# Scaling the u projection straight out of PSUM on VectorE, in place of a ScalarE copy and a VectorE multiply

A Trainium2 kernel in raw Bass, reviewed for correctness before it was run.

## The reference

~~~python
import math
import jax, jax.numpy as jnp
from jax import lax
import numpy as np
D_MODEL = 2048
BATCH = 1
SEQ = 512
DEPTH = 1
CHUNK = 64
Q_BLOCK = 128
EPS = 1e-6
ATT_HEADS = 8
ATT_KV_HEADS = 2
HEAD_DIM = 128
ATT_WIDTH = ATT_HEADS * HEAD_DIM
KV_WIDTH = ATT_KV_HEADS * HEAD_DIM
IDX_HEADS = 16
IDX_DIM = 64
INDEX_TOPK = 256
ROPE_THETA = 500000.0
ROPE_FRACTION = 4
SSM_GROUP_CH = 16
SSM_GROUPS = 32
SSM_WIDTH = SSM_GROUPS * SSM_GROUP_CH
SSM_STATE = 64
DT_MIN = 0.001
DT_MAX = 0.1
N_BRANCH = 2
SPLITS = (ATT_WIDTH, KV_WIDTH, KV_WIDTH, ATT_WIDTH,
          IDX_HEADS * IDX_DIM, IDX_DIM, IDX_HEADS,
          SSM_WIDTH, SSM_WIDTH,
          N_BRANCH * D_MODEL)
IN_WIDTH = sum(SPLITS)
kernel_name = "hybrid_dsa_s5_gated_merge"
def rms_norm(x, g):
    xf = x.astype(jnp.float32)
    y = xf * lax.rsqrt(jnp.mean(xf * xf, axis=-1, keepdims=True) + EPS)
    return (y * g.astype(jnp.float32)).astype(x.dtype)
def partial_rotary(x, positions):
    rd = x.shape[-1] // ROPE_FRACTION
    half = rd // 2
    inv_freq = jnp.exp(-math.log(ROPE_THETA) * jnp.arange(half, dtype=jnp.float32) * (2.0 / rd))
    ang = positions.astype(jnp.float32)[..., None] * inv_freq
    cos = jnp.cos(ang)[:, :, None, :]
    sin = jnp.sin(ang)[:, :, None, :]
    xf = x.astype(jnp.float32)
    x1, x2 = xf[..., :half], xf[..., half:rd]
    rot = jnp.concatenate([x1 * cos - x2 * sin, x2 * cos + x1 * sin], axis=-1).astype(x.dtype)
    return jnp.concatenate([rot, x[..., rd:]], axis=-1)
def dsa_attention(q, k, v, q_idx, k_idx, w_idx):
    b, l = q.shape[:2]
    n_blk = l // Q_BLOCK
    topk = min(INDEX_TOPK, l // 4)
    grp = ATT_HEADS // ATT_KV_HEADS
    key_chunk = jnp.arange(l) // CHUNK
    def to_blocks(a):
        a = a.reshape((b, n_blk, Q_BLOCK) + a.shape[2:])
        return jnp.moveaxis(a, 1, 0)
    q_blocks = to_blocks(q.reshape(b, l, ATT_KV_HEADS, grp, HEAD_DIM))
    qi_blocks = to_blocks(q_idx)
    w_blocks = to_blocks(w_idx)
    gather = jax.vmap(lambda src, ids: src[ids])
    def one_block(args):
        q_blk, qi_blk, w_blk, blk = args
        q_chunk = (blk * Q_BLOCK + jnp.arange(Q_BLOCK)) // CHUNK
        admissible = key_chunk[None, :] <= q_chunk[:, None]
        logits = jnp.einsum("bqhd,bsd->bqhs", qi_blk, k_idx) * (IDX_DIM ** -0.5)
        score = jnp.einsum("bqhs,bqh->bqs", jax.nn.relu(logits), w_blk).astype(jnp.float32)
        score = jnp.where(admissible[None], score, -jnp.inf)
        _, sel = lax.top_k(score, topk)
        valid = (sel // CHUNK) <= q_chunk[None, :, None]
        k_sel = gather(k, sel)
        v_sel = gather(v, sel)
        s = jnp.einsum("bqhgd,bqkhd->bqhgk", q_blk, k_sel).astype(jnp.float32) * (HEAD_DIM ** -0.5)
        s = jnp.where(valid[:, :, None, None, :], s, -jnp.inf)
        p = jax.nn.softmax(s, axis=-1).astype(v.dtype)
        return jnp.einsum("bqhgk,bqkhd->bqhgd", p, v_sel)
    out = lax.map(one_block, (q_blocks, qi_blocks, w_blocks, jnp.arange(n_blk)))
    return jnp.moveaxis(out, 0, 1).reshape(b, l, ATT_WIDTH)
def s5_combine(e1, e2):
    a1r, a1i, b1r, b1i = e1
    a2r, a2i, b2r, b2i = e2
    return (a2r * a1r - a2i * a1i,
            a2r * a1i + a2i * a1r,
            a2r * b1r - a2i * b1i + b2r,
            a2r * b1i + a2i * b1r + b2i)
def s5_ssm(u, a_re, a_im, log_dt, b_re, b_im, c_re, c_im, d_skip):
    bsz, l = u.shape[:2]
    ug = u.reshape(bsz, l, SSM_GROUPS, SSM_GROUP_CH).astype(jnp.float32)
    dt = jnp.exp(log_dt.astype(jnp.float32))[:, None]
    ar = a_re.astype(jnp.float32)
    ai = a_im.astype(jnp.float32)
    mag = jnp.exp(ar * dt)
    lb_re = mag * jnp.cos(ai * dt)
    lb_im = mag * jnp.sin(ai * dt)
    den = ar * ar + ai * ai
    coef_re = ((lb_re - 1.0) * ar + lb_im * ai) / den
    coef_im = (lb_im * ar - (lb_re - 1.0) * ai) / den
    br = b_re.astype(jnp.float32)
    bi = b_im.astype(jnp.float32)
    bb_re = coef_re[..., None] * br - coef_im[..., None] * bi
    bb_im = coef_re[..., None] * bi + coef_im[..., None] * br
    bu_re = jnp.einsum("blgc,gpc->blgp", ug, bb_re)
    bu_im = jnp.einsum("blgc,gpc->blgp", ug, bb_im)
    a_full_re = jnp.broadcast_to(lb_re, bu_re.shape)
    a_full_im = jnp.broadcast_to(lb_im, bu_im.shape)
    _, _, x_re, x_im = lax.associative_scan(s5_combine, (a_full_re, a_full_im, bu_re, bu_im), axis=1)
    y = (jnp.einsum("blgp,gcp->blgc", x_re, c_re.astype(jnp.float32))
         - jnp.einsum("blgp,gcp->blgc", x_im, c_im.astype(jnp.float32))
         + d_skip.astype(jnp.float32) * ug)
    return y.reshape(bsz, l, SSM_WIDTH).astype(u.dtype)
def hybrid_layer(x, positions, g_norm, w_in, b_merge, a_re, a_im, log_dt, ssm_b_re, ssm_b_im,
                 ssm_c_re, ssm_c_im, ssm_d, w_glu, b_glu, w_att_out, w_ssm_out, w_out):
    bsz, l, _ = x.shape
    h = rms_norm(x, g_norm)
    proj = h @ w_in
    offsets = np.cumsum(SPLITS)[:-1].tolist()
    q, k, v, att_gate, q_idx, k_idx, w_idx, u, ssm_gate, merge = jnp.split(proj, offsets, axis=-1)
    q = partial_rotary(q.reshape(bsz, l, ATT_HEADS, HEAD_DIM), positions)
    k = partial_rotary(k.reshape(bsz, l, ATT_KV_HEADS, HEAD_DIM), positions)
    v = v.reshape(bsz, l, ATT_KV_HEADS, HEAD_DIM)
    q_idx = partial_rotary(q_idx.reshape(bsz, l, IDX_HEADS, IDX_DIM), positions)
    k_idx = partial_rotary(k_idx.reshape(bsz, l, 1, IDX_DIM), positions)[:, :, 0]
    w_idx = w_idx * (IDX_HEADS ** -0.5)
    att = dsa_attention(q, k, v, q_idx, k_idx, w_idx)
    y_a = (att * jax.nn.silu(att_gate)) @ w_att_out
    s = jax.nn.gelu(s5_ssm(u, a_re, a_im, log_dt, ssm_b_re, ssm_b_im, ssm_c_re, ssm_c_im, ssm_d))
    s = s * jax.nn.sigmoid(s @ w_glu + b_glu)
    y_b = (s * jax.nn.silu(ssm_gate)) @ w_ssm_out
    gates = jax.nn.sigmoid(merge + b_merge).reshape(bsz, l, N_BRANCH, D_MODEL)
    mixed = gates[:, :, 0] * y_a + gates[:, :, 1] * y_b
    return x + mixed @ w_out
def setup_inputs(seed: int = 0) -> dict:
    key = jax.random.key(seed)
    ks = jax.random.split(key, 20)
    f32 = jnp.float32
    def nrm(k, shape, scale):
        return jax.random.normal(k, shape, f32) * scale
    x = jax.random.normal(ks[0], (BATCH, SEQ, D_MODEL), f32)
    offset = jax.random.randint(ks[1], (BATCH, 1), 0, 4096, dtype=jnp.int32)
    positions = offset + jnp.arange(SEQ, dtype=jnp.int32)[None, :]
    g_norm = 1.0 + nrm(ks[2], (DEPTH, D_MODEL), 0.01)
    w_in = nrm(ks[3], (DEPTH, D_MODEL, IN_WIDTH), D_MODEL ** -0.5)
    b_merge = nrm(ks[4], (DEPTH, N_BRANCH * D_MODEL), 0.01)
    a_re = -0.5 + nrm(ks[5], (DEPTH, SSM_GROUPS, SSM_STATE), 0.01)
    a_im = (math.pi * jnp.arange(SSM_STATE, dtype=f32))[None, None, :] + nrm(ks[6], (DEPTH, SSM_GROUPS, SSM_STATE), 0.01)
    log_dt = jax.random.uniform(ks[7], (DEPTH, SSM_GROUPS), f32, math.log(DT_MIN), math.log(DT_MAX))
    ssm_b_re = nrm(ks[8], (DEPTH, SSM_GROUPS, SSM_STATE, SSM_GROUP_CH), (2 * SSM_GROUP_CH) ** -0.5)
    ssm_b_im = nrm(ks[9], (DEPTH, SSM_GROUPS, SSM_STATE, SSM_GROUP_CH), (2 * SSM_GROUP_CH) ** -0.5)
    ssm_c_re = nrm(ks[10], (DEPTH, SSM_GROUPS, SSM_GROUP_CH, SSM_STATE), SSM_STATE ** -0.5)
    ssm_c_im = nrm(ks[11], (DEPTH, SSM_GROUPS, SSM_GROUP_CH, SSM_STATE), SSM_STATE ** -0.5)
    ssm_d = nrm(ks[12], (DEPTH, SSM_GROUPS, SSM_GROUP_CH), 1.0)
    w_glu = nrm(ks[13], (DEPTH, SSM_WIDTH, SSM_WIDTH), SSM_WIDTH ** -0.5)
    b_glu = nrm(ks[14], (DEPTH, SSM_WIDTH), 0.01)
    w_att_out = nrm(ks[15], (DEPTH, ATT_WIDTH, D_MODEL), ATT_WIDTH ** -0.5)
    w_ssm_out = nrm(ks[16], (DEPTH, SSM_WIDTH, D_MODEL), SSM_WIDTH ** -0.5)
    w_out = nrm(ks[17], (DEPTH, D_MODEL, D_MODEL), D_MODEL ** -0.5)
    g_final = 1.0 + nrm(ks[18], (D_MODEL,), 0.01)
    return {"x": x, "positions": positions, "g_norm": g_norm, "w_in": w_in, "b_merge": b_merge,
            "a_re": a_re, "a_im": a_im, "log_dt": log_dt, "ssm_b_re": ssm_b_re, "ssm_b_im": ssm_b_im,
            "ssm_c_re": ssm_c_re, "ssm_c_im": ssm_c_im, "ssm_d": ssm_d, "w_glu": w_glu, "b_glu": b_glu,
            "w_att_out": w_att_out, "w_ssm_out": w_ssm_out, "w_out": w_out, "g_final": g_final}
def reference(x, positions, g_norm, w_in, b_merge, a_re, a_im, log_dt, ssm_b_re, ssm_b_im,
              ssm_c_re, ssm_c_im, ssm_d, w_glu, b_glu, w_att_out, w_ssm_out, w_out, g_final):
    for i in range(DEPTH):
        x = hybrid_layer(x, positions, g_norm[i], w_in[i], b_merge[i], a_re[i], a_im[i], log_dt[i],
                         ssm_b_re[i], ssm_b_im[i], ssm_c_re[i], ssm_c_im[i], ssm_d[i], w_glu[i], b_glu[i],
                         w_att_out[i], w_ssm_out[i], w_out[i])
    return rms_norm(x, g_final)
_drawn_inputs = setup_inputs
def setup_inputs(seed=0):
    import zlib
    import numpy as np
    out = dict(_drawn_inputs(seed))
    spreads = {}
    factors = {'g_norm': 8.0,
     'b_merge': 42.529,
     'a_re': 64.0,
     'a_im': 48.168,
     'log_dt': 49.48,
     'ssm_b_re': 64.0,
     'ssm_b_im': 64.0,
     'ssm_c_re': 64.0,
     'ssm_c_im': 64.0,
     'b_glu': 64.0,
     'g_final': 32.297}
    for name, (base, spread) in spreads.items():
        noise = np.random.default_rng([zlib.crc32(name.encode()), seed]).standard_normal(out[name].shape)
        drawn = base * np.exp(spread * noise) if base else spread * noise
        out[name] = __import__('jax').numpy.asarray(drawn.astype(out[name].dtype))
    for name, factor in factors.items():
        out[name] = (out[name] * factor).astype(out[name].dtype)
    return out
~~~

## The kernel before

This version passed the check below.

Parts that the change does not touch are left out, as marked.

~~~python
from contextlib import ExitStack
import concourse.bass as bass
import numpy as np
from concourse import mybir
F32 = mybir.dt.float32
F32R = mybir.dt.float32r
I32 = mybir.dt.int32
ALU = mybir.AluOpType
ACT = mybir.ActivationFunctionType
AX_X = mybir.AxisListType.X
P = 128
SEQ = 512
D = 2048
TOK = SEQ // P
KD = D // P
EPS = 1e-6
HEADS, KV_HEADS, HD = 8, 2, 128
ATT_W, KV_W = HEADS * HD, KV_HEADS * HD
IDX_HEADS, IDX_DIM, TOPK, CHUNK = 16, 64, 128, 64
THETA = 500000.0
GROUPS, GCH, STATE = 32, 16, 64
SSM_W = GROUPS * GCH
PAIRS = GROUPS // 2
QUADS = PAIRS // 4
WIDTHS = (ATT_W, KV_W, KV_W, ATT_W, IDX_HEADS * IDX_DIM, IDX_DIM, IDX_HEADS, SSM_W, SSM_W, 2 * D)
COL_Q, COL_K, COL_V, COL_AG, COL_QI, COL_KI, COL_WI, COL_U, COL_SG, COL_MERGE = (
    int(c) for c in np.cumsum((0,) + WIDTHS[:-1]))
W_BLOCKS = ((COL_QI, 8), (COL_K, 2), (COL_V, 2), (COL_Q, 8), (COL_AG, 8), (COL_U, 4), (COL_SG, 4), (COL_MERGE, 32))
W_TILE = {col + P * i: n for n, (col, i) in enumerate((c, i) for c, m in W_BLOCKS for i in range(m))}
HALF = D // 2
UNIT = 2048
SLOTS = 3
REPLACED = -3.4e38
MASKED = -3.0e38
TOOK_BELOW = -3.2e38
ROUND = 1.5 * 2.0 ** 23
PI = float(np.pi)
INV_2PI = float(1.0 / (2.0 * np.pi))
TILES = PAIRS // 2
HALVES = SEQ // 2
BASE = 16
X_CHUNKS = ((0, 1), (1, 2), (2, 4), (4, 8), (8, 12), (12, 14), (14, 15), (15, 16))
SEGMENTS = [("kidx", 1, 1), ("qidx", 8, 1), ("k", 2, 1), ("v", 2, 1), ("q", 8, 1), ("attgate", 8, 1), ("u", 4, 1),
            ("attout", 8, 2), ("merge0", 16, 1), ("ssmgate", 4, 1), ("glu", 1, 4), ("merge1_first", 2, 1),
            ("ssmout", 4, 4), ("merge1", 14, 1), ("out", 0, 1)]
EARLY = 2
HALF_K = KD // 2
MERGE_ORDER = [0, 1, HALF_K, HALF_K + 1] + [k + HALF_K * i for k in range(2, HALF_K) for i in range(2)]
RING = 4 * SLOTS
RING_START = 6
SUM_STEPS = 32
PER_UNIT = {name: k for name, _, k in SEGMENTS}
# ... lines 53 to 57 left out
ITEMS_PER_UNIT = 4
LAG = 4
EARLY_ITEMS = 2
WARM = 4
KEY_FIRST = 4
POOL_UNITS = (23, 24)
ATT_STEPS = {("attgate", 6): range(0, 5), ("attgate", 7): range(5, 10),
# ... lines 65 to 108 left out
def hybrid_kernel(nc, x, positions, b_re, b_im, c_re, c_im, w_glu, w_att_out, w_ssm_out, w_out, g_final,
# ... lines 110 to 116 left out
    w_sums = nc.dram_tensor("w_sums", (2, HALF_K, P, 4, 512), F32).ap()
    with ExitStack() as ctx:
# ... lines 119 to 126 left out
        KB = 1024
# ... lines 128 to 227 left out
        nc.alloc_sbuf_tensor("arena", [P, (cursor[0] - nc.sbuf_base) // 4], F32)
        wide = [ctx.enter_context(nc.psum_tensor(f"banks{2 * i}", [P, 2, 512], F32)) for i in range(4)]
        banks = [wide[i // 2][:, i % 2, :] for i in range(8)]
        stream_bank, pair_bank, turn_bank, sum_bank = banks[0:2], banks[2:4], banks[4:6], banks[6:8]
        def sem(name):
            return ctx.enter_context(nc.semaphore(name))
# ... lines 234 to 292 left out
        LAST_UNIT = UNIT0["out"]
        BLOCKS = 6 * HALF_K
        SPLIT_AT = {2: [(0, 5), (0, 6)], 3: [(0, 7)], 4: [(1, 0), (1, 1)], 5: [(1, 2), (1, 3)], 6: [(1, 4), (1, 5)], 7: [(1, 6), (1, 7)]}
        SPLIT_ORDER = [(0, k) for k in range(5)] + [which for n in sorted(SPLIT_AT) for which in SPLIT_AT[n]]
        LAST_TOKENS = (2, 3, 0, 1)
# ... lines 298 to 320 left out
        G_COL, D_COL = 192, 212
        @block.sync
        def _(sp):
            def raw(slot, k):
                return w_raw[:, slot, :].rearrange("p (k n) -> p k n", k=k)
            def load(u, k, source):
                if u >= SLOTS:
                    sp.wait_ge(tile_done, tiles_through(u - SLOTS))
                sp.dma_start(raw(u % SLOTS, k), source).then_inc(raw_loaded[u % SLOTS], 16)
            def w_in_cols(col):
                return w_tiles[W_TILE[col]]
            def load_x(c):
                first, end = X_CHUNKS[c]
                sp.dma_start(x_fm[:, first:end, :], x_fm_in[:, first:end, :]).then_inc(x_loaded[c], 16)
            def load_tokens(t):
                sp.wait_ge(h_low, 4 * t + 4)
                sp.dma_start(x_tok[:, t, :], x_v[t]).then_inc(tok_loaded[t], 16)
            n0 = IDX_DIM + IDX_HEADS
            key = w_raw[:, 0, 0:KD * n0].rearrange("p (k n) -> p k n", k=KD)
            sp.dma_start(key[:, 0:KEY_FIRST, :], w_key[:, 0:KEY_FIRST, :]).then_inc(key_raw, 16)
            for c in range(len(X_CHUNKS)):
                load_x(c)
                if c == 1:
                    sp.dma_start(key[:, KEY_FIRST:KD, :], w_key[:, KEY_FIRST:KD, :]).then_inc(raw_loaded[0], 16)
            first = raw(1, KD)
            sp.dma_start(first[:, 0:HALF_K, :], w_in_cols(COL_QI)[:, 0:HALF_K, :]).then_inc(first_raw, 16)
            sp.dma_start(first[:, HALF_K:KD, :], w_in_cols(COL_QI)[:, HALF_K:KD, :]).then_inc(raw_loaded[1], 16)
            for i, u in enumerate(units("qidx")):
                if i == 0:
                    continue
                if i == 1:
                    load_tokens(0)
                if i == 2:
                    for t in range(1, TOK):
                        load_tokens(t)
                load(u, KD, w_in_cols(COL_QI + P * i))
            for name, col in (("k", COL_K), ("v", COL_V), ("q", COL_Q), ("attgate", COL_AG), ("u", COL_U)):
                for i, u in enumerate(units(name)):
                    load(u, KD, w_in_cols(col + P * i))
            for i, u in enumerate(units("attout")):
                load(u, 8, w_att_v[:, :, 2 * P * i:2 * P * (i + 1)])
            def turn_u(T):
                i, a = T // 2, T % 2
                if T >= 2:
                    sp.wait_ge(y_done, 4 * T - 4)
                else:
                    sp.wait_ge(tile_done, TILE0["merge0"])
                    sp.wait_ge(u_scaled, QUADS)
                for b in range(2):
                    for par_ in range(2):
                        sp.dma_start(u_turn[64 * b + 32 * par_:64 * b + 32 * par_ + 32, T % 2, :],
                                     uT[64 * a + 32 * b:64 * a + 32 * b + 32, i, par_ * HALVES:(par_ + 1) * HALVES]
                                     ).then_inc(u_moved[T % 2], 16)
            for n, u in enumerate([*units("merge0"), *units("ssmgate")]):
                load(u, KD, w_in_cols(COL_MERGE + P * n if n < KD else COL_SG + P * (n - KD)))
                if n == 2:
                    turn_u(0)
                    turn_u(1)
                if n >= 6 and n % 2 == 0 and n // 2 <= TILES:
                    turn_u(n // 2 - 1)
            load(UNIT0["glu"], 4, w_glu_v)
            for i, u in enumerate(units("merge1_first")):
                load(u, KD, w_in_cols(COL_MERGE + D + P * MERGE_ORDER[i]))
            for i, u in enumerate(units("ssmout")):
                load(u, 4, w_ssm_v[:, :, SSM_W * i:SSM_W * (i + 1)])
            for i, u in enumerate(units("merge1")):
                load(u, KD, w_in_cols(COL_MERGE + D + P * MERGE_ORDER[EARLY + i]))
            def load_part(n, which):
                half, run, k = step_at(n)
                first, end = parts_at(n)[which]
                g = quarter_at(n)
                for g_ in range(g + first, min(g + end, RING)):
                    slot = (RING_START + g_) % RING // 4
                    sp.wait_ge(tile_done, tiles_through(LAST_UNIT - SLOTS + (slot - LAST_UNIT) % SLOTS))
                if g + end > RING:
                    sp.wait_ge(q_done, max(free_at[h - RING] for h in range(max(g + first, RING), g + end)))
                if which or run == 1:
                    source = w_sums[half, k, :, 2 * run:2 * run + 2, :].rearrange("p i n -> p (i n)")
                else:
                    source = w_out_v[:, k + HALF_K * (run == 2), half * HALF:half * HALF + 512 * (end - first)]
                sp.dma_start(raw_ring[:, ring(n, first, end)], source).then_inc(q_loaded[(group_at(n) + which) % 8], 16)
            def load_res(half, t):
                sp.dma_start(res[:, t, half * HALF:(half + 1) * HALF], x_v[t][:, half * HALF:(half + 1) * HALF]
                             ).then_inc(res_loaded[half], 16)
            sp.wait_ge(w_summed, 16 * SUM_STEPS)
            for n in range(BLOCKS):
                for which in range(len(parts_at(n))):
                    load_part(n, which)
                if 12 <= n < 20:
                    if n == 12:
                        sp.wait_ge(m_low, 2 * HALF_K)
                    load_res((n - 12) // TOK, (n - 12) % TOK)
                if n == 4 * HALF_K:
                    sp.wait_ge(q_done, done_at(3 * HALF_K + QUADS - 1, 2, 1))
                    sp.dma_start(g_last[:, :], g_final.rearrange("(a d) -> a d", a=1).to_broadcast([P, D])).then_inc(gf_loaded, 16)
            for i, t in enumerate(LAST_TOKENS[0:3]):
                sp.wait_ge(final_done, i + 1)
                sp.dma_start(out_v[t][:, 0:HALF], res[:, t, 0:HALF]).then_inc(stored, 16)
                sp.wait_ge(final_rest_done, i + 1)
                sp.dma_start(out_v[t][:, HALF:D], res[:, t, HALF:D]).then_inc(stored, 16)
            t = LAST_TOKENS[3]
            for c in range(2):
                for finished, col in ((final_done, c * 512), (final_rest_done, HALF + c * 512)):
                    sp.wait_ge(finished, 4 + c)
                    sp.dma_start(out_v[t][:, col:col + 512], res[:, t, col:col + 512]).then_inc(stored, 16)
            sp.wait_ge(stored, 2 * 16 * TOK + 2 * 16)
        @block.gpsimd
        def _(pool):
# ... lines 429 to 443 left out
            def gates_through(last):
                for u in range(behind[0], min(last, UNIT0["attgate"] + 5) + 1):
                    i = u - UNIT0["attgate"]
                    if i < 6:
                        pool.wait_ge(row_ready, 1)
                        pool.wait_ge(tile_free, TILE0["attgate"] + i + 1)
                        pool.tensor_tensor(gate_a[:, i, :], gate_a[:, i, :], row[:, :], ALU.mult).then_inc(a_gate_scaled, 1)
                    if u + 2 in POOL_UNITS:
                        low_on_pool(u + 2)
                behind[0] = max(behind[0], last + 1)
            step = 0
            for half in range(2):
                for k0 in range(0, HALF_K, 4):
# ... lines 457 to 459 left out
                    for target, source in ((t1, b12), (t3, b22), (t2, b22), (t4, b21)):
                        gates_through(UNIT0["k"] + 2 * step)
                        pool.wait_ge(tile_done, tiles_through(UNIT0["k"] + 2 * step))
                        pool.dma_start(target, source).then_inc(w_summed, 16)
                        step += 1
                    for target, source in ((t1, b11), (t3, b12), (t2, t1), (t4, t2)):
                        gates_through(UNIT0["k"] + 2 * step)
                        pool.wait_ge(tile_done, tiles_through(UNIT0["k"] + 2 * step))
                        pool.wait_ge(w_summed, 16 * step)
                        pool.dma_start(target, source, accum_op=ALU.add).then_inc(w_summed, 16)
                        step += 1
        @block.tensor
        def _(pe):
# ... lines 473 to 493 left out
            def project(name, x_hi, x_lo, k_n):
                per = dict((s, c) for s, _, c in SEGMENTS)[name]
                n_el = per * P
                def body(u, i, between=None):
                    slot = u % SLOTS
                    wait_split(u)
                    for m in range(per):
                        t = (i * per) + (TILE0[name] + m)
                        parity = t % 2
                        if t >= 2:
                            pe.wait_ge(tile_free, t - 1)
                        terms = [(w_hi[:, slot, k * n_el + m * P:k * n_el + (m + 1) * P],
                                  w_lo[:, slot, k * n_el + m * P:k * n_el + (m + 1) * P], k) for k in range(k_n)]
                        out_ap = stream_bank[parity][:, 0:x_hi[0].shape[-1]]
                        product(out_ap, terms, x_hi, x_lo, between).then_inc(tile_done, 1)
                return body
            width = IDX_DIM + IDX_HEADS
# ... lines 511 to 530 left out
            for k in range(KD - LAG, KD):
                last = kidx_low(k)
            last.then_inc(tile_done, 1)
            late_hi = [act_hi[:, k, P:SEQ] for k in range(KD)]
            late_lo = [act_lo[:, k, P:SEQ] for k in range(KD)]
            qi = project("qidx", late_hi, late_lo, KD)
            qi(1, 0, lambda k: pe.wait_ge(first_split, 2) if k == HALF_K - 1 else None)
            pe.wait_ge(tile_free, 1)
            pe.wait_ge(ident_loaded, 16)
            for t in range(TOK):
# ... lines 541 to 544 left out
            def turn_row():
                pe.wait_ge(diag_ready, 1)
                nc.tensor.matmul(sum_bank[0][:, :], ones[:, :], row[:, :], start=True, stop=True).then_inc(row_turned, 1)
            for i in range(1, 8):
                qi(1 + i, i, (lambda k: turn_row() if k == 12 else None) if i == 1 else None)
# ... lines 550 to 563 left out
            for name, count in (("k", 2), ("v", 2), ("q", 8)):
                unit = project(name, h_hi, h_lo, KD)
                for i in range(count):
# ... lines 567 to 570 left out
                    if (name, i) == ("q", 0):
                        pe.wait_ge(wv_ready, 1)
                        pe.wait_ge(tile_free, TILE0["v"] + KV_HEADS)
                        for kv in range(KV_HEADS):
                            for t in range(TOK):
# ... lines 576 to 717 left out
            def third_run(n, part, tb):
# ... lines 719 to 725 left out
                else:
                    block_product(c_banks[tb], n, part, act_lo[:, k, that], act_lo[:, row, that])
            pe.wait_ge(tile_free, TILE0["out"])
            for half in range(2):
                n0 = half * 3 * HALF_K
# ... lines 731 to 758 left out
        def _(act):
# ... lines 760 to 765 left out
            def high_through(u_last):
# ... lines 767 to 772 left out
                highs[0] = max(highs[0], u_last + 1)
            def copy_tile(t, dst, src, func=ACT.Copy, **kw):
                act.wait_ge(tile_done, t + 1)
                nc.scalar.activation(dst, src, func, **kw).then_inc(tile_free, 1)
            act.dma_start(small[:, G_COL:G_COL + KD], params[:, 48:64]).then_inc(params_loaded, 16)
            act.wait_ge(par_go, 1)
# ... lines 779 to 800 left out
            squares_of(0)
            act.wait_ge(tile_done, 1)
            nc.scalar.activation(k_raw[0:IDX_DIM, :], stream_bank[0][0:IDX_DIM, :], ACT.Copy).then_inc(kidx_raw, 1)
            nc.scalar.activation(w_idxT[IDX_DIM:IDX_DIM + IDX_HEADS, :], stream_bank[0][IDX_DIM:IDX_DIM + IDX_HEADS, :],
                                 ACT.Copy).then_inc(tile_free, 1)
            high_through(2)
            squares_of(1)
# ... lines 808 to 871 left out
            def silu_of(i):
# ... lines 873 to 875 left out
                else:
                    act.wait_ge(tile_free, TILE0["attgate"] + i + 1)
                    nc.scalar.activation(ang[:, i - 6, :], gate_a[:, i, :], ACT.Tanh).then_inc(a_gate_ready, 1)
            for i in range(HEADS):
# ... lines 880 to 883 left out
                    attention_step(s)
                    if s == 6:
                        silu_of(6)
                    if s == steps[3 * len(steps) // 4]:
                        high_through(UNIT0["attgate"] + i + 2)
                t = TILE0["attgate"] + i
                if i < 6:
                    copy_tile(t, gate_a[:, i, :], stream_bank[t % 2][:, :])
                high_through(UNIT0["attgate"] + i + 2)
                if i == 2:
                    act.wait_ge(late_params_loaded, 3 * 16)
                    nc.scalar.activation(par[:, 3, :], par[:, 2, :], ACT.Exp).then_inc(par_done, 1)
                    act.wait_ge(par_go, 2)
                    nc.scalar.activation(par[:, 5, :], par[:, 4, :], ACT.Exp).then_inc(par_done, 1)
                    act.wait_ge(par_go, 3)
                    nc.scalar.activation(par[:, 9, :], par[:, 8, :], ACT.Sin).then_inc(par_done, 1)
                    nc.scalar.activation(par[:, 11, :], par[:, 10, :], ACT.Sin, scale=-1.0, bias=small[:, 237:238]
                                         ).then_inc(par_done, 1)
            silu_of(7)
            for i in range(QUADS):
                steps = ATT_STEPS.get(("u", i), ())
                for s in steps:
                    attention_step(s)
                    if s == steps[3 * len(steps) // 4]:
                        high_through(UNIT0["u"] + i + 2)
                if i == QUADS - 1:
                    for h in range(HEADS):
                        act.wait_ge(att_ready, 24 + h + 1)
                        nc.scalar.activation(a_hi[:, h, :], gate_a[:, h, :], ACT.Copy).then_inc(a_high, 1)
                    high_through(UNIT0["u"] + i + 2)
                t = TILE0["u"] + i
                if i == 0:
                    act.wait_ge(tile_free, t)
                copy_tile(t, uT[:, i, :].rearrange("p (s k) -> p k s", s=2), stream_bank[t % 2][:, :].rearrange("p (k s) -> p k s", s=2))
            act.wait_ge(a_low, HEADS)
            for r, src in enumerate((b_re, b_im)):
                for g in range(2):
                    act.dma_start(b_raw[STATE * g:STATE * g + STATE, r, :, :],
                                  src[0].rearrange("(j g) p c -> g p j c", g=2)[g]).then_inc(bc_loaded, 16)
            for r, src in enumerate((c_re, c_im)):
                for g in range(2):
                    act.dma_start(c_nat[:, r, :, STATE * g:STATE * g + STATE],
                                  src[0].rearrange("(q g) c p -> (g c) q p", q=QUADS)).then_inc(bc_loaded, 16)
            act.dma_start(parity[:, :], c_parity).then_inc(bc_loaded, 16)
            for i in range(16):
                t = TILE0["attout"] + i
                if i == 9:
                    act.wait_ge(ssm_w_ready, 1)
                if i == 12:
                    act.wait_ge(ssm_w_turned, 2)
                copy_tile(t, ya[:, i, :], stream_bank[t % 2][:, :])
                if i % 2 == 0:
                    high_through(UNIT0["attout"] + i // 2 + 2)
                if i == 6:
                    act.wait_ge(ssm_w_turned, 1)
                    nc.scalar.activation(c_w[:, 0, :, :].rearrange("p q n -> p (q n)"), sum_bank[0][:, :], ACT.Copy)
                    nc.scalar.activation(c_w[:, 1, :, :].rearrange("p q n -> p (q n)"), sum_bank[1][:, :], ACT.Copy, scale=-1.0
                                         ).then_inc(c_w_done, 1)
                if i == 10:
                    act.wait_ge(cb_done, 1)
                    act.wait_ge(direct_ready, 1)
                    for jj in range(4):
                        a, b = jj // 2, jj % 2
                        here, there = slice(32 * jj, 32 * jj + 32), slice(64 * b, 64 * b + 32)
# ... lines 948 to 950 left out
            def gelu(q):
                for moved in y_moved:
                    act.wait_ge(moved, 64 * (q + 1))
                nc.scalar.activation(uT[:, q, :], uT[:, q, :], ACT.Gelu_apprx_tanh).then_inc(gelu_done, 1)
            def y_out(T):
                i, a = T // 2, T % 2
# ... lines 957 to 961 left out
                for b in range(2):
                    for par_ in range(2):
                        act.dma_start(uT[64 * a + 32 * b:64 * a + 32 * b + 32, i, par_ * HALVES:(par_ + 1) * HALVES],
                                      y_raw[64 * b + 32 * par_:64 * b + 32 * par_ + 32, T % 2, :]).then_inc(y_moved[T % 2], 16)
            act.wait_ge(tile_done, TILE0["merge0"])
            for r in range(2):
                last = nc.scalar.activation(b_w[:, r, 0:4, :].rearrange("p t n -> p (t n)"), (pair_bank, turn_bank)[r][0][:, :], ACT.Copy)
            last.then_inc(b_w_done, 1)
            act.wait_ge(direct_ready, 2)
            def first_sigmoid(j):
                act.wait_ge(tile_free, TILE0["merge0"] + j + 1)
                nc.scalar.activation(gate[:, j % 2, :], gate[:, j % 2, :], ACT.Sigmoid, bias=g_cols[:, j:j + 1]).then_inc(gate_ready, 1)
            for j in range(KD):
# ... lines 975 to 988 left out
            for i in range(QUADS):
                t = TILE0["ssmgate"] + i
                if i == 0:
                    act.wait_ge(tile_free, t)
                if i == 1:
                    y_out(TILES - 1)
# ... lines 995 to 1005 left out
            def merge1_gate(j):
                act.wait_ge(tile_free, merge1_tile(j) + 1)
                nc.scalar.activation(gate[:, j % 2, :], gate[:, j % 2, :], ACT.Sigmoid,
                                     bias=g_cols[:, 16 + MERGE_ORDER[j]:17 + MERGE_ORDER[j]]).then_inc(gate_ready, 1)
# ... lines 1010 to 1013 left out
            def high_of_second(k):
                row = HALF_K + k
                nc.scalar.activation(act_hi[:, row, :], ya[:, row, :], ACT.Copy)
                nc.scalar.activation(act_lo[:, k, :], yb[:, row, :], ACT.Copy).then_inc(m_high, 1)
            def high_of_quarters(n):
                for which in range(len(parts_at(n))):
# ... lines 1020 to 1026 left out
            for i in range(KD):
                t = TILE0["ssmout"] + i
                if i == 0:
                    act.wait_ge(tile_free, t)
                copy_tile(t, yb[:, i, :].rearrange("p (k s) -> p s k", s=2), stream_bank[t % 2][:, :].rearrange("p (s k) -> p s k", s=2))
                if i % 4 == 2:
# ... lines 1033 to 1108 left out
        def _(dve):
# ... lines 1110 to 1174 left out
            dve.wait_ge(row_turned, 1)
            v.tensor_copy(row[:, :], sum_bank[0][:, :]).then_inc(row_ready, 1)
            dve.wait_ge(row_ready, 1)
            low_through(4)
            dve.wait_ge(table_done, 6)
            def by_pairs(ap):
                return ap.rearrange("p (k s) -> p s k", s=2)
            def scale_a_gate(i):
                t = TILE0["attgate"] + i
                dve.wait_ge(tile_done, t + 1)
                dve.wait_ge(tile_free, t)
                v.scalar_tensor_tensor(gate_a[:, i, :], stream_bank[t % 2][:, :], 0.5, row[:, :], ALU.mult, ALU.mult).then_inc(tile_free, 1)
            def scale_s_gate(i):
                dve.wait_ge(tile_free, TILE0["ssmgate"] + i + 1)
                g_ = gate_s[:, i, :].rearrange("p (s k) -> p s k", s=2)
                v.tensor_tensor(g_, g_, by_pairs(row[:, :]), ALU.mult).then_inc(s_gate_scaled, 1)
            idx_partner = [q + 8 if q < 8 else q - 8 if q < 16 else q for q in range(32)]
            head_partner = [(q + 16) % 32 for q in range(32)]
# ... lines 1193 to 1215 left out
            for i in range(8):
                if i == 7:
                    dve.wait_ge(wv_ready, 1)
                    for n in range(EARLY_ITEMS):
                        add_item(n)
                dve.wait_ge(tile_free, TILE0["qidx"] + i + 1)
                raw = q_slot(i)
                link(rotate(raw, rot_idx, idx_partner, P, P))
# ... lines 1224 to 1243 left out
            for b in range(1, TOK):
                for h in range(IDX_HEADS):
# ... lines 1246 to 1250 left out
                    if n % ITEMS_PER_UNIT == 0:
# ... lines 1252 to 1254 left out
                        if unit < 2 or unit >= 4:
                            dve.wait_ge(tile_free, t + 1)
                            buf = kT[:, unit, :] if unit < 2 else qT[:, unit - 4, :]
                            rotate(buf, rot_head, head_partner).then_inc(qk_ready, 1)
# ... lines 1259 to 1271 left out
            RDEN, LM = LDT, DT
# ... lines 1273 to 1277 left out
            dve.wait_ge(par_done, 1)
            v.tensor_tensor(p_(ZR), p_(AR), p_(DT), ALU.mult).then_inc(par_go, 1)
            tt(p_(TH), p_(AI), p_(DT), ALU.mult)
            reduce_angle(p_(TH), p_(KT))
            v.scalar_tensor_tensor(p_(ATH), p_(TH), -1.0, p_(TH), ALU.mult, ALU.max).then_inc(par_go, 1)
            low_through(UNIT0["attgate"] + 4)
            dve.wait_ge(par_done, 4)
            tt(p_(LBR), p_(MAG), p_(COS), ALU.mult)
            tt(p_(LBI), p_(MAG), p_(SIN), ALU.mult)
            tt(p_(T1), p_(AR), p_(AR), ALU.mult)
            tt(p_(T2), p_(AI), p_(AI), ALU.mult)
            tt(p_(DEN), p_(T1), p_(T2), ALU.add)
            link(v.reciprocal(p_(RDEN), p_(DEN)))
            link(v.tensor_scalar(p_(LM), p_(LBR), 1.0, None, ALU.subtract))
            tt(p_(T1), p_(LM), p_(AR), ALU.mult)
            tt(p_(T2), p_(LBI), p_(AI), ALU.mult)
            tt(p_(T1), p_(T1), p_(T2), ALU.add)
            tt(p_(CR), p_(T1), p_(RDEN), ALU.mult)
            tt(p_(T1), p_(LBI), p_(AR), ALU.mult)
            tt(p_(T2), p_(LM), p_(AI), ALU.mult)
            tt(p_(T1), p_(T1), p_(T2), ALU.subtract)
            tt(p_(CI), p_(T1), p_(RDEN), ALU.mult)
            rotors = [(p_(COS), p_(SIN))] + [(rot[:, 0, l, :], rot[:, 1, l, :]) for l in range(8)]
            for (c_, s_), (c2, s2) in zip(rotors, rotors[1:]):
                tt(p_(T1), c_, c_, ALU.mult)
                tt(p_(T2), s_, s_, ALU.mult)
                tt(c2, p_(T1), p_(T2), ALU.subtract)
                link(v.scalar_tensor_tensor(s2, c_, 2.0, s_, ALU.mult, ALU.mult))
            low_through(UNIT0["attgate"] + 6)
            low_after = {1: 28, 4: 29, 13: 30, 17: 31, 25: 32, 34: 33}
            items = [(b, h) for b in range(TOK) for h in range(HEADS)]
            for s in range(len(items) + 3):
                if s in (6, 10):
                    scale_a_gate(6 + (s == 10))
                if s < len(items):
                    b, h = items[s]
                    dve.wait_ge(scores_done, s + 1)
                    if s >= 3:
                        dve.wait_ge(p_turned, s - 2)
                    v.tensor_tensor_reduce(probs[:, s % 3, 0:(b + 1) * P], pair_bank[s % 2][:, 0:(b + 1) * P], biases[b], 1.0,
                                           REPLACED, ALU.add, ALU.max, small[:, 32 + s:33 + s]).then_inc(masked, 1)
                    dve.wait_ge(masked, s + 1)
                    v.tensor_scalar(small[:, 64 + s:65 + s], small[:, 32 + s:33 + s], -(HD ** -0.5), None, ALU.mult
                                    ).then_inc(nmax_ready, 1)
                if 1 <= s <= len(items):
                    i = s - 1
                    b, h = items[i]
                    dve.wait_ge(exp_done, i + 1)
                    link(v.reciprocal(small[:, 128 + i:129 + i], small[:, 96 + i:97 + i]))
                    pr = probs[:, i % 3, 0:(b + 1) * P]
                    v.tensor_scalar(pr, pr, small[:, 128 + i:129 + i], None, ALU.mult).then_inc(probs_ready, 1)
                if s >= 3:
                    i = s - 3
                    b, h = items[i]
                    dve.wait_ge(pv_done, i + 1)
                    if b == 0:
                        dve.wait_ge(a_gate_ready, h + 1)
                        if h >= 6:
                            link(v.scalar_tensor_tensor(gate_a[:, h, :], ang[:, h - 6, :], 1.0, gate_a[:, h, :], ALU.add, ALU.mult))
                    ga = gate_a[:, h, b * P:(b + 1) * P]
                    v.tensor_tensor(ga, sum_bank[i % 2][:, 0:P], ga, ALU.mult).then_inc(att_ready, 1)
                if s in low_after:
                    low_through(low_after[s])
            for h in range(HEADS):
                dve.wait_ge(a_high, h + 1)
                v.tensor_tensor(a_lo[:, h, :], gate_a[:, h, :], a_hi[:, h, :].bitcast(F32), ALU.subtract).then_inc(a_low, 1)
            low_through(UNIT0["u"] + 5)
            for i in range(QUADS):
                dve.wait_ge(tile_free, TILE0["u"] + i + 1)
                u_ = uT[:, i, :].rearrange("p (s k) -> p s k", s=2)
                v.tensor_tensor(u_, u_, by_pairs(row[:, :]), ALU.mult).then_inc(u_scaled, 1)
            def spread(col, n_):
                return col.unsqueeze(2).to_broadcast([P, PAIRS, n_])
            dve.wait_ge(bc_loaded, 9 * 16)
            t_b = b_blk[:, 0, :, 0, 0, :]
            for r, op in ((0, ALU.subtract), (1, ALU.add)):
                tt(b_bar[:, r, :, :], b_raw[:, r, :, :], spread(p_(CR), GCH), ALU.mult)
                tt(t_b, b_raw[:, 1 - r, :, :], spread(p_(CI), GCH), ALU.mult)
                tt(b_bar[:, r, :, :], b_bar[:, r, :, :], t_b, op)
            low_through(UNIT0["attout"] + 2)
            for r, op in ((0, ALU.subtract), (1, ALU.add)):
                tt(b_lam[:, r, :, :], b_bar[:, r, :, :], spread(p_(LBR), GCH), ALU.mult)
                tt(t_b, b_bar[:, 1 - r, :, :], spread(p_(LBI), GCH), ALU.mult)
                tt(b_lam[:, r, :, :], b_lam[:, r, :, :], t_b, op)
            for r in range(2):
                for par_, b_ in ((0, b_lam), (1, b_bar)):
                    for g in range(2):
                        link(v.tensor_scalar(b_blk[:, r, :, par_, g, :], b_[:, r, :, :], cols[:, 2 + g:3 + g], None, ALU.mult))
                link(v.tensor_copy(b_own[:, r, :, :, :], b_blk[:, r, :, 1, :, :]))
            par_b = parity[:, :].unsqueeze(1).to_broadcast([P, QUADS, P])
            link(v.tensor_tensor(c_nat[:, 0, :, :], c_nat[:, 0, :, :], par_b, ALU.mult))
            last = v.tensor_tensor(c_nat[:, 1, :, :], c_nat[:, 1, :, :], par_b, ALU.mult)
            last.then_inc(ssm_w_ready, 1)
            dve.wait_ge(ssm_w_ready, 1)
            tt(p_(AR), p_(MAG), p_(MAG), ALU.mult)
            link(v.memset(e_fine[:, 0, :, :, 0:1], 1.0))
            link(v.memset(e_fine[:, 1, :, :, 0:1], 0.0))
            low_through(UNIT0["attout"] + 3)
            spares = [b_raw[:, :, :, :].rearrange("p r j c -> p (r j c)"), b_bar[:, :, :, :].rearrange("p r j c -> p (r j c)")]
            for l in range(4):
                n_ = 2 ** l
# ... lines 1379 to 1427 left out
            def next_gate(j):
                t = TILE0["merge0"] + j
                dve.wait_ge(tile_done, t + 1)
                dve.wait_ge(tile_free, t)
                if j >= 2:
                    dve.wait_ge(gate_used, j - 1)
                v.tensor_tensor(gate[:, j % 2, :], stream_bank[t % 2][:, :], row[:, :], ALU.mult).then_inc(tile_free, 1)
                if j:
                    merge_gate(j - 1)
            low_through(UNIT0["merge0"] + 1)
            dve.wait_ge(tile_done, TILE0["merge0"])
            for r in range(2):
                last = v.tensor_copy(b_w[:, r, 4:8, :].rearrange("p t n -> p (t n)"), (pair_bank, turn_bank)[r][1][:, :])
# ... lines 1441 to 1488 left out
            def split_s(k, ready):
                link(v.tensor_copy(s_hi[:, k, :], uT[:, k, :]))
                v.tensor_tensor(s_lo[:, k, :], uT[:, k, :], s_hi[:, k, :].bitcast(F32), ALU.subtract).then_inc(ready, 1)
            for k in range(QUADS):
                if k == QUADS - 1:
# ... lines 1494 to 1504 left out
            for k in range(QUADS):
                dve.wait_ge(tile_free, TILE0["glu"] + k + 1)
                link(v.tensor_tensor(uT[:, k, :], uT[:, k, :], gate_glu[:, k, :], ALU.mult))
            low_through(UNIT0["merge1_first"] + 1)
            for k in range(QUADS):
                split_s(k, g_ready)
            def scale_late_gate(j):
                t = merge1_tile(j)
                dve.wait_ge(tile_done, t + 1)
                dve.wait_ge(tile_free, t)
                v.tensor_tensor(gate[:, j % 2, :], stream_bank[t % 2][:, :], row[:, :], ALU.mult).then_inc(tile_free, 1)
            dve.wait_ge(gate_used, KD)
            scale_late_gate(0)
# ... lines 1518 to 1533 left out
            def low_of_second(k):
# ... lines 1535 to 1537 left out
                v.tensor_tensor(ya_r[:, row, :], ya[:, row, :], act_hi[:, row, :].bitcast(F32), ALU.subtract)
                v.tensor_tensor(act_lo[:, row, :], yb[:, row, :], act_lo[:, k, :].bitcast(F32), ALU.subtract).then_inc(m_low, 1)
            def low_of_quarters(n):
                for which in range(len(parts_at(n))):
# ... lines 1542 to 1654 left out
_INS = ["x", "positions", "g_norm", "w_in", "b_merge", "a_re", "a_im", "log_dt", "ssm_b_re", "ssm_b_im", "ssm_c_re",
        "ssm_c_im", "ssm_d", "w_glu", "b_glu", "w_att_out", "w_ssm_out", "w_out", "g_final"]
_DIRECT = ["x", "positions", "ssm_b_re", "ssm_b_im", "ssm_c_re", "ssm_c_im", "w_glu", "w_att_out", "w_ssm_out", "w_out", "g_final"]
def kernel(**inputs):
# ... lines 1659 to 1664 left out
    for name, a in ({name: given[name] for name in _DIRECT} | laid | constants()).items():
        arrays[f"in_{name}"] = a
        args.append(nc.dram_tensor(f"in_{name}", a.shape, mybir.dt.from_np(a.dtype), kind="ExternalInput").ap())
    out = nc.dram_tensor("out_dram", (1, SEQ, D), F32, kind="ExternalOutput").ap()
# ... lines 1669 to 1672 left out
~~~

## The change

The four u tiles used to be copied from PSUM by ScalarE and then multiplied by the norm row on VectorE. The change merges both passes into `scale_u`, a single VectorE multiply that reads the stream bank, applies `row`, writes `uT` in its even/odd layout and frees the bank. Two of the four calls run among the attention steps and two after them. The `u_scaled` semaphore gives way to `tile_free` as the signal for the DMAs that turn u.

~~~diff
--- before.py
+++ after.py
@@ -364,9 +364,9 @@
                 if T >= 2:
                     sp.wait_ge(y_done, 4 * T - 4)
                 else:
                     sp.wait_ge(tile_done, TILE0["merge0"])
-                    sp.wait_ge(u_scaled, QUADS)
+                    sp.wait_ge(tile_free, TILE0["u"] + QUADS)
                 for b in range(2):
                     for par_ in range(2):
                         sp.dma_start(u_turn[64 * b + 32 * par_:64 * b + 32 * par_ + 32, T % 2, :],
                                      uT[64 * a + 32 * b:64 * a + 32 * b + 32, i, par_ * HALVES:(par_ + 1) * HALVES]
@@ -910,12 +910,8 @@
                     for h in range(HEADS):
                         act.wait_ge(att_ready, 24 + h + 1)
                         nc.scalar.activation(a_hi[:, h, :], gate_a[:, h, :], ACT.Copy).then_inc(a_high, 1)
                     high_through(UNIT0["u"] + i + 2)
-                t = TILE0["u"] + i
-                if i == 0:
-                    act.wait_ge(tile_free, t)
-                copy_tile(t, uT[:, i, :].rearrange("p (s k) -> p k s", s=2), stream_bank[t % 2][:, :].rearrange("p (k s) -> p k s", s=2))
             act.wait_ge(a_low, HEADS)
             for r, src in enumerate((b_re, b_im)):
                 for g in range(2):
                     act.dma_start(b_raw[STATE * g:STATE * g + STATE, r, :, :],
@@ -1304,12 +1300,20 @@
                 tt(c2, p_(T1), p_(T2), ALU.subtract)
                 link(v.scalar_tensor_tensor(s2, c_, 2.0, s_, ALU.mult, ALU.mult))
             low_through(UNIT0["attgate"] + 6)
             low_after = {1: 28, 4: 29, 13: 30, 17: 31, 25: 32, 34: 33}
+            def scale_u(i):
+                t = TILE0["u"] + i
+                dve.wait_ge(tile_done, t + 1)
+                dve.wait_ge(tile_free, t)
+                v.tensor_tensor(uT[:, i, :].rearrange("p (s k) -> p k s", s=2), stream_bank[t % 2][:, :].rearrange("p (k s) -> p k s", s=2),
+                                row[:, :].rearrange("p (k s) -> p k s", s=2), ALU.mult).then_inc(tile_free, 1)
             items = [(b, h) for b in range(TOK) for h in range(HEADS)]
             for s in range(len(items) + 3):
                 if s in (6, 10):
                     scale_a_gate(6 + (s == 10))
+                if s in (19, 28):
+                    scale_u((s - 19) // 9)
                 if s < len(items):
                     b, h = items[s]
                     dve.wait_ge(scores_done, s + 1)
                     if s >= 3:
@@ -1340,13 +1344,11 @@
                     low_through(low_after[s])
             for h in range(HEADS):
                 dve.wait_ge(a_high, h + 1)
                 v.tensor_tensor(a_lo[:, h, :], gate_a[:, h, :], a_hi[:, h, :].bitcast(F32), ALU.subtract).then_inc(a_low, 1)
+            scale_u(2)
             low_through(UNIT0["u"] + 5)
-            for i in range(QUADS):
-                dve.wait_ge(tile_free, TILE0["u"] + i + 1)
-                u_ = uT[:, i, :].rearrange("p (s k) -> p s k", s=2)
-                v.tensor_tensor(u_, u_, by_pairs(row[:, :]), ALU.mult).then_inc(u_scaled, 1)
+            scale_u(3)
             def spread(col, n_):
                 return col.unsqueeze(2).to_broadcast([P, PAIRS, n_])
             dve.wait_ge(bc_loaded, 9 * 16)
             t_b = b_blk[:, 0, :, 0, 0, :]
~~~

## The check

The check is the build for the chip, then a run in the instruction-level simulator with its race detector on. The run must end, and the outputs must be finite and agree with the reference within bounds. The ways it can end:

A. it passes
B. a data race: two accesses to the same memory (SBUF, PSUM or DRAM) that nothing orders, a PSUM bank conflict among them
C. a semaphore race: a wait that different increments can meet, or an increment or clear that is not ordered with a wait and can change what the wait sees
D. deadlock or hang: instructions wait on each other for ever, whether the build finds the cycle, the simulator stops, or the run times out
E. NaN or inf turns up in an output or on the way
F. wrong values: finite, but they differ from the reference by more than the check allows
G. a read of memory that was never written or still holds another tile's data, or an access out of bounds
H. the build refuses the kernel: no space, an operand or instruction that the hardware rules do not allow, or a check of the builder such as low-precision accumulation
I. the chip stops the program with an error

## The review, before the run

**Tile numbers.** From `SEGMENTS`, attgate holds tiles 21–28, u 29–32, attout 33–48, and merge0 starts at 49. Stream banks alternate by `t % 2`. `project` makes PE wait `pe.wait_ge(tile_free, t - 1)` before tile t. That wait is only meaningful if the increments of `tile_free` come in tile order.

**Arithmetic and layout: safe.** The old path wrote `uT` viewed `(s k)` from the bank viewed `(k s)`, then multiplied by `by_pairs(row)`. The new line uses `p k s` views of all three operands, so the elements pair up the same way. There is one PSUM input, one SBUF input and an SBUF output, which VectorE allows. `row` was ready long before.

**Counts: safe.** Four ScalarE increments become four VectorE increments, so `tile_free` still reaches 33 after u. The visible wait on `u_scaled` is replaced.

**Progress: probably safe.**
- `scale_u(0)` at s = 19 needs `tile_done` 30 and `tile_free` 29. The second comes from `scale_a_gate(7)` at s = 10.
- PE tile 31 needs `tile_free` 30, and tile 32 needs 31. These come at s = 19 and s = 28.
- The u rows of `ATT_STEPS` are not shown. The old high/low schedule fits u0 ending near step 18 and u1 near step 27, so neither call should wait for a PE step that needs a later VectorE trip.
- `low_through(34)` between `scale_u(2)` and `scale_u(3)` needs ScalarE's `high_through(34)`. ScalarE issues that before its `a_low` wait.

**`uT` reuse: probably safe.** u0 and u1 were already written in mid-attention. u2 and u3 are now written later than before. ScalarE's loads of `b_raw` and `c_nat` lose their order behind u3, but they still follow `a_low`, which comes after the last `pv_done`. The u projection's operands stay live into the merge projections, so they are unlikely to share those bytes.

**Hand-overs of `tile_free`: least trust.** Wherever the freeing engine changes, the earlier code has a guard:
- `scale_a_gate`, `next_gate` and `scale_late_gate` wait for `tile_free` to reach t.
- The ScalarE loops for ssmgate and ssmout have `if i == 0: act.wait_ge(tile_free, t)`, and the old u loop had it too.

The change moves the VectorE-to-ScalarE hand-over from attgate/u to u/attout. It deletes the guard from u and adds none to attout. The first attout trip is just `copy_tile(t, ya[:, i, :], ...)`, which waits only for `tile_done` ≥ 34.

Does anything else order `scale_u(3)` before that copy?
- ScalarE's `act.wait_ge(a_low, HEADS)` is met before `scale_u(2)`.
- PE tile 33 waits for `tile_free` ≥ 32, which is `scale_u(2)`. It also needs the split of unit 33, done at s = 34.
- On VectorE, `low_through(34)` and `scale_u(3)` both come after that.

So PE can finish tile 33 and ScalarE can free it while `scale_u(3)` is still pending. VectorE's increment for tile 32 and ScalarE's for tile 33 are unordered.

PE then waits for `tile_free` ≥ 33 before tile 34, and either increment can meet that wait. If ScalarE's does, PE overwrites stream bank 0 (34 % 2) while VectorE still has to read tile 32 from it. SP's new `sp.wait_ge(tile_free, TILE0["u"] + QUADS)` also waits for 33 and inherits the ambiguity. Its preceding `tile_done` wait implies only counts, not that this particular increment landed.

In likely timing VectorE wins, since PE has a whole product to run before ScalarE can copy. The values would then be right, but a detector that judges order by semaphores should still object. A first `act.wait_ge(tile_free, TILE0["attout"])` in the attout loop would close it.

Chances: A 12%, B 8%, C 70%, D 5%, E 1%, F 2%, G 1%, H 1%, I 0%.

Forecast: C

## The result

The version failed with a semaphore race.

~~~text
SemaphoreRace: Activation (I-6908) increments semaphore 106:tile_free from 33 to 34 and is not ordered after PE (I-2864)'s wait for it >= 33, which can be met by DVE (I-8751) (incremented it to 33) and also by this update: on hardware the wait may pass after either.
~~~

## The repair

A later version passed the same check. Against the failing version:

~~~diff
--- before.py
+++ after.py
@@ -921,18 +921,20 @@
                     act.dma_start(c_nat[:, r, :, STATE * g:STATE * g + STATE],
                                   src[0].rearrange("(q g) c p -> (g c) q p", q=QUADS)).then_inc(bc_loaded, 16)
             act.dma_start(parity[:, :], c_parity).then_inc(bc_loaded, 16)
             for i in range(16):
                 t = TILE0["attout"] + i
                 if i == 9:
                     act.wait_ge(ssm_w_ready, 1)
                 if i == 12:
                     act.wait_ge(ssm_w_turned, 2)
+                if i == 0:
+                    act.wait_ge(tile_free, t)
                 copy_tile(t, ya[:, i, :], stream_bank[t % 2][:, :])
                 if i % 2 == 0:
                     high_through(UNIT0["attout"] + i // 2 + 2)
                 if i == 6:
                     act.wait_ge(ssm_w_turned, 1)
                     nc.scalar.activation(c_w[:, 0, :, :].rearrange("p q n -> p (q n)"), sum_bank[0][:, :], ACT.Copy)
                     nc.scalar.activation(c_w[:, 1, :, :].rearrange("p q n -> p (q n)"), sum_bank[1][:, :], ACT.Copy, scale=-1.0
                                          ).then_inc(c_w_done, 1)
                 if i == 10:
~~~

## Why

**The fault.** `tile_free` is a single counter that two engines raise. A wait on it means "tiles up to here are free" only if the releases come in tile order. The change moves the place where the releases pass from VectorE to ScalarE, removes the guard at the old place and puts none at the new one.

**The numbers.** `SEGMENTS` puts the u tiles at 29 to 32, and attout starts at tile 33. With one release per tile, the 33rd increment is for tile 32, which is now `scale_u(3)` on VectorE. The 34th is for tile 33, which is `copy_tile(t, ya[:, i, :], ...)` on ScalarE in the attout trip i = 0. These match the message: DVE "incremented it to 33", and Activation goes "from 33 to 34". The PE wait for 33 matches `pe.wait_ge(tile_free, t - 1)` at t = 34, assuming attout uses `project`, whose call for it is not printed.

**Why the two increments were unordered.**
- ScalarE's copy of tile 33 waits only for `tile_done` ≥ 34, through `act.wait_ge(tile_done, t + 1)`.
- PE's work on tile 33 needs `tile_free` ≥ 32, which `scale_u(2)` supplies, and the split of unit 33, which comes at s = 34 through `low_after`.
- On VectorE, `low_through(UNIT0["u"] + 5)` and then `scale_u(3)` come after both of these.
- ScalarE's `act.wait_ge(a_low, HEADS)` is met before `scale_u(2)`, so it does not help.

Tile 33 could therefore be computed and released while `scale_u(3)` had yet to read tile 32. The count would go to 33 through ScalarE, and PE's wait would pass. Tile 34 would then start in stream bank 0 (34 % 2), the bank that still holds tile 32. In the simulated run VectorE did come first. The detector objects because no wait enforced that.

**Why the earlier version passed.** ScalarE released both the u and the attout tiles, so program order covered 32 to 33. The hand-over lay between attgate tile 28 (`scale_a_gate(7)`) and u tile 29, and the deleted `if i == 0: act.wait_ge(tile_free, t)` guarded it. The releases of tiles 28 to 32 are now all on VectorE, so program order covers them.

**The repair.** It adds only `if i == 0:` and `act.wait_ge(tile_free, t)` to the attout loop, before `copy_tile`. There t is 33, so ScalarE holds back its release of tile 33 until the count is 33. At that point the only increment that can supply the 33rd is VectorE's for tile 32. PE's wait for 33 then has a single meaning. This is a cure: it makes the bank's reuse depend on the read that must precede it. Every line of the repair serves this. The merged multiply, the VectorE schedule and SP's new wait stay as they were, and the version passed, so none of them fails the check on its own.

**Not settled.** The instruction numbers are tied to source lines by the counts alone. Whether the outputs of the failing run would have been right is not shown, since the race ended the check first.

## On a chip

It could do harm: the engines run independently, and if ScalarE released tile 33 before `scale_u(3)` read tile 32, PE could write stream bank 0 before or during VectorE's read. The Trainium skill's page "PSUM — Partial Sum Buffer" says that accesses overlapping in time raise a collision error and give the reader mostly wrong data; a write that came wholly before the read would replace tile 32's values. VectorE came first in the simulated run; PE has a whole product to finish before ScalarE can copy, but VectorE has `low_through(34)` to do as well, and no chip run is shown (not run).

## The review in hindsight

The review was right in letter and cause. What decided it was listing each place where the engine that raises `tile_free` changes and looking for a guard there: "It deletes the guard from u and adds none to attout." Counting the releases then showed that PE's wait for 33 could be met by either engine, and the wait it proposed is the one the repair adds.

One worry went too far. It says SP's wait "inherits the ambiguity. Its preceding `tile_done` wait implies only counts". For tile 48 to finish, PE must have seen `tile_free` at 47. Without VectorE's increment for tile 32, that needs ScalarE's releases up to tile 47. But attout trip i = 9 (tile 42) waits for `ssm_w_ready`, which VectorE raises after `scale_u(3)` in its own program. So in either case the last u tile was scaled before SP's first u DMAs. The repaired version keeps SP's wait unchanged and passes.

## What to carry to other kernels

When work that releases a shared buffer moves from one engine to another, list every trip where the releasing engine changes, before and after the move. Where the releases are counted on one semaphore and a wait on it could be met by either engine's increment, each such trip needs an order, such as a wait, that holds the next engine's first increment until the previous engine's last one has landed; a guard at the old place does not carry over. With two banks in flight, a wait that the producer finished the newer tile need not say that the tile just before it, in the other bank, has been read.
